# A change to a kernel

A Trainium2 kernel in raw Bass for eight cores. Each change is traced through the code before it is run; then its result is given, and at the end why.

## The inputs

From the reference program:

~~~python
D_MODEL = 1024
BATCH = 16
SEQ = 4096
DEPTH = 4
N_META = 16
HEAD_DIM = 64
N_Q_HEADS = D_MODEL // HEAD_DIM
N_KV_HEADS = N_Q_HEADS // 4
GQA_GROUP = N_Q_HEADS // N_KV_HEADS
QKV_WIDTH = (N_Q_HEADS + 2 * N_KV_HEADS) * HEAD_DIM
WINDOW = 128
BLOCK = WINDOW
ROPE_THETA = 10000.0
LRU_WIDTH = D_MODEL
LRU_BLOCKS = 4
LRU_BLOCK_W = LRU_WIDTH // LRU_BLOCKS
CONV_W = 4
LRU_C = 8.0
D_FF = 256 * (-(-(8 * D_MODEL) // (3 * 256)))
N_ATTN_LAYERS = (DEPTH + 1) // 2
N_LRU_LAYERS = DEPTH // 2
ALPHA = (2.0 * DEPTH) ** 0.25
BETA = (8.0 * DEPTH) ** -0.25
LN_EPS = 1e-5
kernel_name = 'hybrid_swa_sink_rglru_deepnorm_meta'
def setup_inputs(seed: int = 0) -> dict:
    key = jax.random.key(seed)
    ks = jax.random.split(key, 20)
    D = D_MODEL
    NA, NL = N_ATTN_LAYERS, N_LRU_LAYERS
    nrm = jax.random.normal
    x = nrm(ks[0], (BATCH, SEQ, D), jnp.float32)
    meta_tokens = nrm(ks[1], (N_META, D), jnp.float32)
    attn_w_qkv = nrm(ks[2], (NA, D, QKV_WIDTH), jnp.float32) * D ** -0.5
    attn_sinks = nrm(ks[3], (NA, N_Q_HEADS), jnp.float32)
    attn_w_o = nrm(ks[4], (NA, N_Q_HEADS * HEAD_DIM, D), jnp.float32) * (N_Q_HEADS * HEAD_DIM) ** -0.5 * BETA
    lru_w_in = nrm(ks[5], (NL, D, 2 * LRU_WIDTH), jnp.float32) * D ** -0.5
    lru_conv_w = nrm(ks[6], (NL, CONV_W, LRU_WIDTH), jnp.float32) * CONV_W ** -0.5
    lru_conv_b = 0.01 * nrm(ks[7], (NL, LRU_WIDTH), jnp.float32)
    lru_w_a = nrm(ks[8], (NL, LRU_BLOCKS, LRU_BLOCK_W, LRU_BLOCK_W), jnp.float32) * LRU_BLOCK_W ** -0.5
    lru_b_a = 0.01 * nrm(ks[9], (NL, LRU_BLOCKS, LRU_BLOCK_W), jnp.float32)
    lru_w_i = nrm(ks[10], (NL, LRU_BLOCKS, LRU_BLOCK_W, LRU_BLOCK_W), jnp.float32) * LRU_BLOCK_W ** -0.5
    lru_b_i = 0.01 * nrm(ks[11], (NL, LRU_BLOCKS, LRU_BLOCK_W), jnp.float32)
    a_c = jax.random.uniform(ks[12], (NL, LRU_WIDTH), jnp.float32, minval=0.9, maxval=0.999)
    a0 = a_c ** (1.0 / LRU_C)
    lru_lambda = jnp.log(a0) - jnp.log1p(-a0)
    lru_w_out = nrm(ks[13], (NL, LRU_WIDTH, D), jnp.float32) * LRU_WIDTH ** -0.5 * BETA
    ffn_w_gate_up = nrm(ks[14], (DEPTH, D, 2 * D_FF), jnp.float32) * D ** -0.5
    ffn_w_down = nrm(ks[15], (DEPTH, D_FF, D), jnp.float32) * D_FF ** -0.5 * BETA
    ln_mix_g = 1.0 + 0.05 * nrm(ks[16], (DEPTH, D), jnp.float32)
    ln_mix_b = 0.05 * nrm(ks[17], (DEPTH, D), jnp.float32)
    ln_ffn_g = 1.0 + 0.05 * nrm(ks[18], (DEPTH, D), jnp.float32)
    ln_ffn_b = 0.05 * nrm(ks[19], (DEPTH, D), jnp.float32)
    return {'x': x, 'meta_tokens': meta_tokens,
            'attn_w_qkv': attn_w_qkv, 'attn_sinks': attn_sinks, 'attn_w_o': attn_w_o,
            'lru_w_in': lru_w_in, 'lru_conv_w': lru_conv_w, 'lru_conv_b': lru_conv_b,
            'lru_w_a': lru_w_a, 'lru_b_a': lru_b_a, 'lru_w_i': lru_w_i, 'lru_b_i': lru_b_i,
            'lru_lambda': lru_lambda, 'lru_w_out': lru_w_out,
            'ffn_w_gate_up': ffn_w_gate_up, 'ffn_w_down': ffn_w_down,
            'ln_mix_g': ln_mix_g, 'ln_mix_b': ln_mix_b, 'ln_ffn_g': ln_ffn_g, 'ln_ffn_b': ln_ffn_b}
~~~

## The kernel

This version passes the check below. Parts that the changes do not touch are left out, as marked.

~~~python
import numpy as np
from contextlib import ExitStack
import concourse.bass as bass
import concourse.mybir as mybir
from concourse.bass_utils import run_bass_kernel_spmd
F32 = mybir.dt.float32
BF16 = mybir.dt.bfloat16
AF = mybir.ActivationFunctionType
ALU = mybir.AluOpType
TNAME = {AF.Tanh: "Tanh", AF.Exp: "Exp", AF.Ln: "Ln", AF.Sqrt: "Sqrt", AF.Gelu_apprx_tanh: "Gelu"}
D = 1024
KC = 8
DFF = 2816
FC = 22
HC = 11
NMETA = 16
DEPTH = 4
NLAY = 4
ALPHA = (2.0 * DEPTH) ** 0.25
EPS = 1e-5
OFF = 4
M0 = OFF
R0 = OFF + NMETA
CH = 512
NB = CH // 128
W = R0 + CH
SLOT = 2048
ORDER = [0, 4, 1, 5, 2, 6, 3, 7, 8, 12, 9, 13, 10, 14, 11, 15]
class Res:
    __slots__ = ("w", "r", "psum", "tw", "te", "tr")
    def __init__(self, psum=False):
        self.w = None
        self.r = {}
        self.psum = psum
        self.tw = 0.0
        self.te = ""
        self.tr = {}
class Eng:
    def __init__(self, name, eng, sem):
        self.name, self.eng, self.sem, self.cnt, self.seen = name, eng, sem, 0, {}
        self.t = 0.0
        self.busy = 0.0
class DSem:
    def __init__(self, key, sem):
        self.key, self.sem, self.cnt = key, sem, 0
def units(c0, c1):
# ... lines 47 to 54 left out
class Buf:
    def __init__(self, t, nk):
        self.t = t
        self.res = [[Res() for _ in range(NB + 1)] for _ in range(nk)]
    def rs(self, k, c0, c1):
        return [self.res[k][u] for u in units(c0, c1)]
    def rsk(self, ks, c0, c1):
        return [self.res[k][u] for k in ks for u in units(c0, c1)]
TABS = {"Tanh": (0, 11), "Exp": (0, 6), "Ln": (5, 6), "Sqrt": (3,), "Gelu": (11,)}
LAT = 0.07
MODEL = []
WIN = 72
class Atom:
    __slots__ = ("en", "items", "preds", "succ", "done", "idx", "filler", "mark", "bank")
    def __init__(self, en, idx, filler):
        self.en, self.idx, self.filler = en, idx, filler
        self.items, self.preds, self.succ = [], set(), []
        self.done, self.mark, self.bank = False, None, None
class Flow:
    def __init__(self, gen):
        self.gen, self.pending, self.lw, self.lr = gen, [], {}, {}
        self.open, self.idx, self.filler = None, 0, False
        self.block, self.ended = None, False
    def new(self, en):
        at = Atom(en, self.idx, self.filler)
        self.idx += 1
        self.pending.append(at)
        return at
    def add(self, at, item):
        at.items.append(item)
        reads, writes = item[1], item[2]
# ... lines 86 to 107 left out
class Sched:
    def __init__(self, nc, es):
        self.nc = nc
        self.es = es
        self.E = {}
        for n, a in [("pe", nc.tensor), ("act", nc.scalar), ("dve", nc.vector), ("pool", nc.gpsimd), ("sp", nc.sync)]:
            self.E[n] = Eng(n, a, es.enter_context(nc.semaphore("s_" + n)))
        self.nds = 0
        self.cur = None
        self.tab = -1
        self.dmat = 0.0
        self.turn = {}
    def dsem(self):
        self.nds += 1
        return DSem("d%d" % self.nds, self.es.enter_context(self.nc.semaphore("d%d" % self.nds)))
# ... lines 123 to 155 left out
    def op(self, en, fn, reads=(), writes=(), inc=True, dur=0.7, tab=None, bank=None, glue=False):
        item = (fn, reads, writes, inc, dur, tab, None)
        f = self.cur
        if f is None:
            at = Atom(en, 0, False)
            at.items.append(item)
            self.commit(at)
            return
        at = f.open
        if not (en == "pe" and at is not None and (glue or (at.bank == bank and len(at.items) < 4))):
            at = f.new(en)
            at.bank = bank
        f.open = at if en == "pe" else None
        f.add(at, item)
    def dma(self, qn, ds, parts, reads=(), writes=(), kb=256):
        item = (parts, reads, writes, True, kb, None, ds)
        f = self.cur
        if f is None:
            at = Atom(qn, 0, False)
            at.items.append(item)
            self.commit(at)
            return
        f.open = None
        f.add(f.new(qn), item)
# ... lines 180 to 209 left out
        for fn, reads, writes, inc, dur, tab, ds in at.items:
# ... lines 211 to 223 left out
        for i, (fn, reads, writes, inc, dur, tab, ds) in enumerate(at.items):
# ... lines 225 to 257 left out
        at.done = True
        for x in at.succ:
            x.preds.discard(at)
    def fill(self, f):
        while not f.ended and len(f.pending) < WIN:
            if f.block is not None:
                if self.turn.get(f.block[0], 0) < f.block[1]:
                    return
                f.block = None
            self.cur = f
            try:
                v = next(f.gen)
            except StopIteration:
                f.ended = True
                v = None
            if v is not None:
                if v[0] == "acquire":
                    f.block = (v[1], v[2])
                elif v[0] == "release":
                    self.marker(v[1])
                    f.filler = False
                else:
                    f.filler = v[1]
            f.open = None
            self.cur = None
    def run(self, flows):
        while True:
            best = None
            marked = False
            for f in flows:
                self.fill(f)
                f.pending = [a for a in f.pending if not a.done]
                for at in f.pending:
                    if at.preds:
                        continue
                    if at.mark is not None:
                        self.commit(at)
                        marked = True
                        break
                    t = self.estimate(at)
                    if best is None or t < best[0] - 1e-6:
                        best = (t, at)
            if marked:
                continue
            if best is None:
                assert all(f.ended and not f.pending for f in flows)
                return
            self.commit(best[1])
class Ring:
    def __init__(self, S, slots, scr, scr_r):
        self.S, self.slots, self.scr, self.scr_r = S, slots, scr, scr_r
        self.seq = []
        self.issued = 0
        self.used = 0
    def _issue(self):
        pid, cols, src, cast = self.seq[self.issued]
        t, r, ld, st, cd = self.slots[self.issued % len(self.slots)]
# ... lines 315 to 323 left out
        pid, cols, src, cast = self.seq[self.used]
        t, r, ld, st, cd = self.slots[self.used % n]
# ... lines 326 to 329 left out
def split(U, first):
    n = (U * 128 + NMETA + CH - 1) // CH
    sizes = [U // n] * n
    order = list(range(1, n, 2)) + list(range((n - 1) // 2 * 2, -1, -2)) if first else (
        list(range(0, n, 2)) + list(range(n // 2 * 2 - 1, 0, -2)))
    for i in order[:U % n]:
        sizes[i] += 1
    return [(sum(sizes[:i]), sizes[i]) for i in range(n)]
class Stream:
    def place(self, c, block):
        self.u0, self.nu = block
        self.meta = self.s == 0 and c == 0
        self.c0 = M0 if self.meta else R0
        self.c1 = R0 + 128 * self.nu
        self.p0 = 0 if self.meta else NMETA + 128 * self.u0
    def __init__(self, s, h, hb, banks):
        self.s, self.h, self.hb, self.banks, self.bi = s, h, hb, banks, 0
    def bank(self, lo=0, hi=4):
        self.bi += 1
        return self.banks[lo + self.bi % (hi - lo)]
def build(NSEQ, SEQ, layers):
    T = NMETA + SEQ
    nc = bass.Bass("TRN2", target_bir_lowering=False, dynamic_dma_scratch_size=4096)
    dt = lambda name, shape: nc.dram_tensor(name, shape, F32, kind="ExternalInput").ap()
    hin = dt("hin", [NSEQ, D, T])
    hout = nc.dram_tensor("hout", [NSEQ, D, T], F32, kind="ExternalOutput").ap()
# ... lines 356 to 367 left out
    def flat(ap, cols):
        return lambda t: [(t[:, 0:cols], ap)]
    npc = [0]
    def number(pieces):
        out = []
        for cols, src in pieces:
            out.append((npc[0], cols, src))
            npc[0] += 1
        return out
    ffn_pieces, mix_pieces = [], []
# ... lines 378 to 388 left out
        ffn_pieces.append(number([(2048, flat(wgu_d[l, jj], 2048)) for jj in range(FC)] +
                                 [(HC * 128, flat(wdn_d[l, m, hh], HC * 128)) for m in range(KC) for hh in range(2)]))
    scr = nc.dram_tensor("wscr", [npc[0], 128, SLOT], BF16, kind="Internal").ap()
    scr_r = [Res() for _ in range(npc[0])]
    with ExitStack() as es:
        S = Sched(nc, es)
        sb = lambda name, shape, d=F32: es.enter_context(nc.sbuf_tensor(name, shape, d))
        banks = [(es.enter_context(nc.psum_tensor("ps%d" % i, [128, 512], F32)), Res(True), i) for i in range(8)]
        streams = []
        for s in range(NSEQ):
            streams.append(Stream(s, Buf(sb("h%d" % s, [128, KC, W]), KC), Buf(sb("hb%d" % s, [128, KC, W], BF16), KC),
                                  banks[4 * s:4 * s + 4]))
        actf_b = Buf(sb("actf", [128, FC, W], BF16), FC)
        actm = Buf(sb("actm", [128, 16, W], BF16), 16)
        fring = Ring(S, [(sb("wf%d" % i, [128, SLOT], BF16), Res(), S.dsem(), S.dsem(), S.dsem()) for i in range(5)], scr, scr_r)
        mring = Ring(S, [(sb("wm%d" % i, [128, SLOT], BF16), Res(), S.dsem(), S.dsem(), S.dsem()) for i in range(3)], scr, scr_r)
        prm = sb("prm_s", [128, 272])
        prm_r = Res()
        cst = sb("cst_s", [128, 1536], BF16)
        cst_r = Res()
        ident = cst[:, 0:128]
        perm = cst[:, 128:256]
        onesD = cst[:, 256:384]
# ... lines 412 to 415 left out
        drv_r = Res()
        sgt = sb("sgt", [128, 2, 512])
        sgt_r = [Res() for _ in range(2)]
        lnz = sb("lnz", [128, 2 * NSEQ, 512])
        lnz_r = [Res() for _ in range(2 * NSEQ)]
        lnst = sb("lnst", [128, 2, 512])
        lnst_r = [Res(), Res()]
        lnsq = sb("lnsq", [128, 4, 512], BF16)
        lnsq_r = [Res() for _ in range(4)]
        xbr = sb("xbr", [128, 4, 512], BF16)
        xbr_r = [Res() for _ in range(4)]
# ... lines 427 to 432 left out
        hst = sb("hst", [128, NSEQ, 2, KC])
        hst_r = [[[Res() for _ in range(KC)] for _ in range(2)] for _ in range(NSEQ)]
        chist = sb("chist", [128, NSEQ, 2, KC, 4], BF16)
        chist_r = [[Res() for _ in range(2)] for _ in range(NSEQ)]
        dg = sb("dg", [128, 4, 1024], BF16)
        dg_r = [Res() for _ in range(32)]
        arena = sb("arena", [128, 12288])
        aprev = [[]]
        def ares(acur, c0, c1):
            r = Res()
            for a0, a1, o in aprev[0]:
                if a0 < c1 and a1 > c0:
                    for t in list(o.r.values()) + ([o.w] if o.w is not None else []):
                        x = r.r.get(t[0])
                        if x is None or x[2] < t[2]:
                            r.r[t[0]] = t
                    for k, v in list(o.tr.items()) + [(o.te, o.tw)]:
                        r.tr[k] = max(r.tr.get(k, 0.0), v)
            acur.append((c0, c1, r))
            return r
        ld_ds = [[S.dsem() for _ in range(KC)] for _ in range(NSEQ)]
        st_ds = [[S.dsem() for _ in range(KC)] for _ in range(NSEQ)]
        c_ds = S.dsem()
        c2_ds = S.dsem()
        rp_ds = S.dsem()
        lnc = [0] * NSEQ
        lnk = [0] * NSEQ
        def free(ap):
            n = 1
            for x in list(ap.shape)[1:]:
                n *= x
            return n
        def mm(bk, p0, p1, n, lhsT, rhs, start, stop, reads, inc=None, glue=False, dur=None):
            S.op("pe", lambda e: e.matmul(bk[0][p0:p1, 0:n], lhsT, rhs, start=start, stop=stop),
                 reads=reads, writes=[bk[1]], inc=(stop if inc is None else inc),
                 dur=max(n / 2400.0, 0.105) if dur is None else dur, bank=bk[2], glue=glue)
        def actf(out, in_, func, reads, writes, bias=None, scale=None):
            kw = {}
            d = 0.2 + free(out) * 0.00076
            if bias is not None:
                kw["bias"] = bias
                d += 0.0 if isinstance(bias, float) else 0.1
            if scale is not None:
                kw["scale"] = scale
                d += 0.0 if isinstance(scale, float) else 0.1
            tab = TNAME.get(func)
            S.op("act", lambda e: e.activation(out, in_, func, **kw), reads=reads, writes=writes, dur=d, tab=tab)
        def tt(out, a, b, op, reads, writes, eng="dve", rate=0.00122):
            S.op(eng, lambda e: e.tensor_tensor(out, a, b, op), reads=reads, writes=writes,
                 dur=0.07 + free(out) * (rate if eng == "dve" else 0.00245))
        def stt(out, a, sc, b, op0, op1, reads, writes):
            S.op("dve", lambda e: e.scalar_tensor_tensor(out, a, sc, b, op0, op1), reads=reads, writes=writes,
                 dur=0.07 + free(out) * 0.00122)
        def tsc(out, a, s1, s2, op0, op1, reads, writes, eng="dve"):
            if op1 is None:
                S.op(eng, lambda e: e.tensor_scalar(out, a, s1, None, op0), reads=reads, writes=writes,
                     dur=0.12 + free(out) * 0.00122)
            else:
                S.op(eng, lambda e: e.tensor_scalar(out, a, s1, s2, op0, op1), reads=reads, writes=writes,
                     dur=0.12 + free(out) * 0.00127)
        def cpy(out, a, reads, writes):
            S.op("dve", lambda e: e.tensor_copy(out, a), reads=reads, writes=writes, dur=0.07 + free(out) * 0.00122)
        def pcol(i):
            return prm[:, i:i + 1]
        S.dma("sp", c_ds, [(prm[:], prm_d)], writes=[prm_r])
# ... lines 498 to 518 left out
        class Stats:
            def __init__(self, st):
                self.st = st
                self.bm, self.be = st.banks[0], st.banks[1]
                self.q = []
                self.i = 0
            def produced(self, m):
                h = self.st.h
                c0, c1 = self.st.c0, self.st.c1
                n = c1 - c0
                sl = 2 * self.st.s + lnc[self.st.s] % 2
                lnc[self.st.s] += 1
                hr = h.rs(m, c0, c1)
                actf(xbr[:, sl, 0:n], h.t[:, m, c0:c1], AF.Copy, hr, [xbr_r[sl]])
                actf(lnsq[:, sl, 0:n], h.t[:, m, c0:c1], AF.Square, hr, [lnsq_r[sl]])
                self.q.append(sl)
            def flush(self, keep):
                while len(self.q) > keep:
                    sl = self.q.pop(0)
                    i = self.i
                    self.i = i + 1
                    n = self.st.c1 - self.st.c0
                    mm(self.bm, 0, 128, n, onesD, xbr[:, sl, 0:n], i == 0, i == KC - 1, [xbr_r[sl], cst_r], inc=True)
                    mm(self.be, 0, 128, n, onesD, lnsq[:, sl, 0:n], i == 0, i == KC - 1, [lnsq_r[sl], cst_r], inc=True)
        def ln_s2(q, bm, be, n, eps):
            actf(lnst[:, q, 0:n], bm[0][:, 0:n], AF.Square, [bm[1]], [lnst_r[q]])
            tt(lnst[:, q, 0:n], be[0][:, 0:n], lnst[:, q, 0:n], ALU.subtract, [be[1], lnst_r[q]], [lnst_r[q]])
            actf(lnst[:, q, 0:n], lnst[:, q, 0:n], AF.Ln, [lnst_r[q]], [lnst_r[q]], bias=eps)
            actf(be[0][:, 0:n], lnst[:, q, 0:n], AF.Exp, [lnst_r[q]], [be[1]], scale=-0.5)
        def ln_s3(st, c0, c1, bm, br, gi, bi, k, want_hb):
            h, hb = st.h, st.hb
            n = c1 - c0
# ... lines 551 to 559 left out
            tsc(h.t[:, k, c0:c1], lnz[:, q, 0:n], pcol(gi + k), pcol(bi + k), ALU.mult, ALU.add,
                [lnz_r[q], prm_r], hr, eng="pool")
        def ln_tail(st, gi, bi, eps, want_hb=True):
            bm, be = st.banks[0], st.banks[1]
            ln_s2(st.s, bm, be, st.c1 - st.c0, eps)
            yield None
            for k in range(KC):
                ln_s3(st, st.c0, st.c1, bm, be, gi, bi, k, want_hb)
                yield None
        def ffn(st, l):
            h, hb = st.h, st.hb
            subs = [(st.c0, st.c1)]
            for j in range(FC):
                t, r = fring.next()
                wg = t[:, 0:1024].rearrange("p (k n) -> p k n", k=KC)
                wu = t[:, 1024:2048].rearrange("p (k n) -> p k n", k=KC)
                for (c0, c1) in subs:
                    n = c1 - c0
                    bg, bu = st.bank(), st.bank()
                    for k in range(KC):
                        mm(bg, 0, 128, n, wg[:, k, :], hb.t[:, k, c0:c1], k == 0, k == KC - 1, [r] + hb.rs(k, c0, c1))
                    q = j % 2
                    actf(sgt[:, q, 0:n], bg[0][:, 0:n], AF.Tanh, [bg[1]], [sgt_r[q]], scale=0.5)
                    stt(sgt[:, q, 0:n], sgt[:, q, 0:n], 1.0, bg[0][:, 0:n], ALU.add, ALU.mult,
                        [sgt_r[q], bg[1]], [sgt_r[q]])
                    yield None
                    for k in range(KC):
                        mm(bu, 0, 128, n, wu[:, k, :], hb.t[:, k, c0:c1], k == 0, k == KC - 1, [r] + hb.rs(k, c0, c1))
                    tt(actf_b.t[:, j, c0:c1], sgt[:, q, 0:n], bu[0][:, 0:n], ALU.mult, [sgt_r[q], bu[1]],
                       actf_b.rs(j, c0, c1))
                    yield None
            acc = Stats(st)
            for m in range(KC):
                bks = {}
                for hh in range(2):
                    t, r = fring.next()
                    wd = t[:, 0:HC * 128].rearrange("p (j n) -> p j n", j=HC)
                    for (c0, c1) in subs:
                        n = c1 - c0
                        if hh == 0:
                            bks[c0] = st.bank(2, 4)
                        bk = bks[c0]
                        for jj in range(HC):
                            j = hh * HC + jj
                            mm(bk, 0, 128, n, wd[:, jj, :], actf_b.t[:, j, c0:c1], j == 0, j == FC - 1,
                               [r] + actf_b.rs(j, c0, c1), inc=(jj == HC - 1))
                        if hh == 1:
                            if m == KC - 1 and (c0, c1) == subs[-1]:
                                yield ("release", "F")
                            hr = h.rs(m, c0, c1)
                            stt(h.t[:, m, c0:c1], h.t[:, m, c0:c1], 2.0 * ALPHA, bk[0][:, 0:n], ALU.mult, ALU.add,
                                hr + [bk[1]], hr)
                            acc.produced(m)
                    if hh == 0:
                        acc.flush(0)
                    yield None
            acc.flush(0)
            yield None
        def out_proj(st, gi, bi, eps, scale):
            h, hb = st.h, st.hb
            subs = [(st.c0, st.c1)]
            acc = Stats(st)
            for m in range(KC):
                if m % 2 == 0:
                    t, r = mring.next()
                    wv = t[:, 0:2048].rearrange("p (k n) -> p k n", k=KC)
                for (c0, c1) in subs:
                    n = c1 - c0
                    mh = m % 2
                    bk = st.bank(2, 4)
                    for k in range(KC):
                        mm(bk, 0, 128, n, wv[:, k, mh * 128:(mh + 1) * 128], hb.t[:, k, c0:c1],
                           k == 0, k == KC - 1, [r] + hb.rs(k, c0, c1))
                    if m == KC - 1 and (c0, c1) == subs[-1]:
                        yield ("release", "M")
                    hr = h.rs(m, c0, c1)
                    stt(h.t[:, m, c0:c1], h.t[:, m, c0:c1], scale * ALPHA, bk[0][:, 0:n], ALU.mult, ALU.add,
                        hr + [bk[1]], hr)
                    acc.produced(m)
                yield None
                acc.flush(1)
            acc.flush(0)
            yield None
            yield from ln_tail(st, gi, bi, eps)
        def attention(st, l, c):
# ... lines 645 to 648 left out
            CW, CE = 128 * nu, st.c1
# ... lines 650 to 654 left out
            V = a16[:, 1024:2048].rearrange("p (b n) -> p b n", b=NB)
# ... lines 656 to 722 left out
                for s2 in range(1, NSEQ):
                    cpy(kcar[:, s2, j, :, 0:16], kcar[:, 0, j, :, 0:16], [kcar_r[0][j][0]], [kcar_r[s2][j][0]])
                    cpy(vcar[0:16, s2, j, 0, :], vcar[0:16, 0, j, 0, :], [vcar_r[0][j][0]], [vcar_r[s2][j][0]])
            def keygroups(u, pair):
                gs = []
                for half in range(2):
                    g = 2 * pair + half
                    lo, hi = 64 * half, 64 * half + 64
                    vs = slice(g * 64, (g + 1) * 64)
                    kg = [(kcar[lo:hi, s, j, pair, 0:128], kcar_r[s][j], vcar[:, s, j, 0, vs],
                           [vcar_r[s][j][0]], 16, 1 if u == 0 else None)]
                    b = u - 1
                    if b == 0 and c > 0:
                        kg.append((kcar[lo:hi, s, j, pair, 16:144], [kcar_r[s][j][1]],
                                   vcar[:, s, j, 1, vs], [vcar_r[s][j][1]], 128, 0))
                    elif b > 0:
                        kg.append((kT[lo:hi, pair, (b - 1) * 128:b * 128], [kT_r[pair][b - 1]],
                                   V[:, b - 1, vs], [V_r[b - 1]], 128, 0))
                    if u > 0:
                        kg.append((kT[lo:hi, pair, b * 128:(b + 1) * 128], [kT_r[pair][b]],
                                   V[:, b, vs], [V_r[b]], 128, 1))
                    gs.append(kg)
                return list(zip(*gs))
# ... lines 746 to 748 left out
            def geom(u):
                return (M0, 16) if u == 0 else (R0 + 128 * (u - 1), 128)
            def scores(u, pair, kgs):
                ua, nq = geom(u)
                N = 4 * nq
# ... lines 754 to 778 left out
            def pv(u, pair, ex, first, last):
                ua, nq = geom(u)
                N = 4 * nq
                for half in range(2):
                    E_, Er, vap, vres, nk = ex[half]
                    mm(bo, 64 * half, 64 * half + 64, N, vap, E_[:, 0:N], first, last, vres + [Er], inc=False,
                       glue=half == 1, dur=0.03 if half else 0.03 + N / 2400.0)
                for half in range(2):
                    E_, Er, vap, vres, nk = ex[half]
                    mm(bd, 64 * half, 64 * half + 64, N, ones16 if nk == 16 else ones64, E_[:, 0:N], first, last,
                       [cst_r, Er], inc=(half == 1), glue=True, dur=0.03 if half else 0.03 + N / 2400.0)
            ncnt = [0]
            def norm(u, pair):
                ua, nq = geom(u)
                N = 4 * nq
                q = ncnt[0] % 2
                ncnt[0] += 1
                sk = drv[:, 32 + j * 8 + pair * 4:32 + j * 8 + pair * 4 + 4]
                skb = bass.AP(sk.tensor, sk.offset, [list(sk.ap[0]), [1, 4], [0, nq]])
                d3 = dn[:, q, 0:N].rearrange("p (a b) -> p a b", a=4)
                tt(d3, skb, bd[0][:, 0:N].rearrange("p (a b) -> p a b", a=4), ALU.add, [bd[1], drv_r], [dn_r[q]])
                actf(dn[:, q, 0:N], dn[:, q, 0:N], AF.Ln, [dn_r[q]], [dn_r[q]])
                actf(dn[:, q, 0:N], dn[:, q, 0:N], AF.Exp, [dn_r[q]], [dn_r[q]], scale=-1.0)
                ores = hb.rsk(range(4 * pair, 4 * pair + 4), ua, ua + nq)
                tt(hb.t[:, 4 * pair:4 * pair + 4, ua:ua + nq],
                   d3, bo[0][:, 0:N].rearrange("p (a b) -> p a b", a=4), ALU.mult,
                   [bo[1], dn_r[q]], ores)
# ... lines 806 to 816 left out
                        yield None
            pv(*prev)
            norm(prev[0], prev[1])
            if c < len(st.blocks) - 1:
                actf(kcar[:, s, j, :, 16:144], kT[:, :, CW - 128:CW], AF.Copy,
                     [kT_r[0][nu - 1], kT_r[1][nu - 1]], [kcar_r[s][j][1]])
                actf(vcar[:, s, j, 1, :], V[:, nu - 1, :], AF.Copy, [V_r[nu - 1]], [vcar_r[s][j][1]])
# ... lines 824 to 826 left out
        def lru(st, l, c):
# ... lines 828 to 831 left out
            CW, CE = 128 * nu, st.c1
            subs = [(st.c0, st.c1)]
            acur = []
            pb = 128 + j * 64
            y = arena[:, 0:4096].rearrange("p (k n) -> p k n", k=KC)
            y_r = [ares(acur, 512 * i, 512 * i + 512) for i in range(KC)]
            yb = arena[:, 4096:5120].bitcast(BF16).rearrange("p (k n) -> p k n", k=4)
            yb_r = [ares(acur, 4096 + 256 * i, 4352 + 256 * i) for i in range(4)]
            tm = arena[:, 5120:12288].rearrange("p (s n) -> p s n", s=14)
            tm_r = [ares(acur, 5120 + 512 * i, 5632 + 512 * i) for i in range(14)]
            fc = st.c0
            cpy(actm.t[:, 8:16, fc - 3:fc], chist[:, s, j, :, 0:3], [chist_r[s][j]], actm.rsk(range(8, 16), fc - 3, fc))
            for oc in range(16):
# ... lines 845 to 848 left out
                for (c0, c1) in subs:
# ... lines 850 to 854 left out
                    ar = actm.rs(oc, c0, c1)
                    if oc < 8:
                        actf(actm.t[:, oc, c0:c1], bk[0][:, 0:n], AF.Gelu_apprx_tanh, [bk[1]], ar)
                        if True:
                            for i4 in range(4):
                                tap, k4 = i4, oc
                                tsc(dg[:, tap, k4 * 128:(k4 + 1) * 128], ident, pcol(pb + tap * 8 + k4), None,
                                    ALU.mult, None, [cst_r, prm_r], [dg_r[8 * tap + k4]])
                    else:
                        cpy(actm.t[:, oc, c0:c1], bk[0][:, 0:n], [bk[1]], ar)
                    yield None
# ... lines 866 to 873 left out
            tcnt = [0]
            def conv(k, c0, c1):
                n = c1 - c0
                bk = st.bank()
                for tap in range(4):
                    mm(bk, 0, 128, n, dg[:, tap, k * 128:(k + 1) * 128], actm.t[:, 8 + k, c0 - 3 + tap:c1 - 3 + tap],
                       tap == 0, tap == 3, [dg_r[8 * tap + k]] + actm.rs(8 + k, c0 - 3, c1))
                actf(y[:, k, 0:n], bk[0][:, 0:n], AF.Identity, [bk[1], prm_r], [y_r[k]], bias=pcol(pb + 32 + k))
                tsc(yb[:, k % 4, 0:n], bk[0][:, 0:n], pcol(pb + 32 + k), None, ALU.add, None, [bk[1], prm_r], [yb_r[k % 4]])
            def gates(k, c0, c1):
                n = c1 - c0
                kq = k % 4
                blk, mh = k // 2, k % 2
                br_, bi_ = st.bank(), st.bank()
                for g, bk in enumerate((br_, bi_)):
                    for kk in range(2):
                        yk = (2 * blk + kk) % 4
                        mm(bk, 0, 128, n, wg[g][:, blk, kk, mh * 128:(mh + 1) * 128], yb[:, yk, 0:n],
                           kk == 0, kk == 1, [ra if g == 0 else ri, yb_r[yk]])
                TH, TI = 8 + (tcnt[0] % 2), 10 + (tcnt[0] % 2)
                tcnt[0] += 1
                actf(tm[:, TH, 0:n], br_[0][:, 0:n], AF.Tanh, [br_[1], drv_r], [tm_r[TH]],
                     bias=drv[:, 64 + j * 8 + k:64 + j * 8 + k + 1], scale=0.5)
                actf(tm[:, TI, 0:n], bi_[0][:, 0:n], AF.Tanh, [bi_[1], drv_r], [tm_r[TI]],
                     bias=drv[:, 80 + j * 8 + k:80 + j * 8 + k + 1], scale=0.5)
                actf(tm[:, kq, 0:n], tm[:, TH, 0:n], AF.Exp, [tm_r[TH], drv_r], [tm_r[kq]],
                     bias=drv[:, j * 8 + k:j * 8 + k + 1], scale=drv[:, j * 8 + k:j * 8 + k + 1])
                tt(tm[:, 4 + kq, 0:n], tm[:, kq, 0:n], tm[:, kq, 0:n], ALU.mult, [tm_r[kq]], [tm_r[4 + kq]], eng="pool")
                stt(y[:, k, 0:n], tm[:, TI, 0:n], 1.0, y[:, k, 0:n], ALU.add, ALU.mult, [tm_r[TI], y_r[k]], [y_r[k]])
            def scan(k, c0, c1):
                n = c1 - c0
                kq = k % 4
                HS = 12 + (k % 2)
                tt(y[:, k, 0:n], y[:, k, 0:n], tm[:, 4 + kq, 0:n], ALU.mult, [y_r[k], tm_r[4 + kq]], [y_r[k]], eng="pool")
                S.op("dve", lambda e: e.tensor_tensor_scan(tm[:, HS, 0:n], tm[:, kq, 0:n], y[:, k, 0:n],
                                                           hst[:, s, j, k:k + 1], ALU.mult, ALU.add),
                     reads=[tm_r[kq], y_r[k], hst_r[s][j][k]], writes=[tm_r[HS]], dur=0.1 + n * 0.0033)
                cpy(hst[:, s, j, k:k + 1], tm[:, HS, n - 1:n], [tm_r[HS]], [hst_r[s][j][k]])
                if small:
                    for s2 in range(1, NSEQ):
                        cpy(hst[:, s2, j, k:k + 1], tm[:, HS, NMETA - 1:NMETA], [tm_r[HS]], [hst_r[s2][j][k]])
                tt(hb.t[:, k, c0:c1], tm[:, HS, 0:n], actm.t[:, k, c0:c1], ALU.mult,
                   [tm_r[HS]] + actm.rs(k, c0, c1), hb.rs(k, c0, c1))
            for (c0, c1) in sorted(subs):
                n = c1 - c0
                for kb in range(2):
# ... lines 920 to 934 left out
        def load_h(st, c):
            s, c0, c1 = st.s, st.c0, st.c1
            h, hb = st.h, st.hb
            for k in range(KC):
                S.dma("sp", ld_ds[s][k], [(h.t[:, k, c0:c1], hin[s, k * 128:(k + 1) * 128, st.p0:st.p0 + c1 - c0])],
                      writes=h.rs(k, c0, c1))
            yield None
            for k in range(KC):
                actf(hb.t[:, k, c0:c1], h.t[:, k, c0:c1], AF.Copy, h.rs(k, c0, c1), hb.rs(k, c0, c1))
                yield None
        def store_h(st, c):
            s = st.s
            p0 = NMETA + 128 * st.u0
            for k in range(KC):
                S.dma("sp", st_ds[s][k], [(hout[s, k * 128:(k + 1) * 128, p0:p0 + 128 * st.nu], st.h.t[:, k, R0:st.c1])],
                      reads=st.h.rs(k, R0, st.c1))
        def tail(st, c, l):
            yield from ln_tail(st, l * 32 + 16, l * 32 + 24, 4.0 * EPS, l < NLAY - 1)
            if l == NLAY - 1:
                yield None
                store_h(st, c)
                yield None
        for st in streams:
            st.blocks = split(SEQ // 128, st.s == 0)
        jobs = [(c, l) for c in range(len(streams[0].blocks)) for l in range(NLAY)]
        cast = lambda s, c: s == 0 and c == 0
        for i, (c, l) in enumerate(jobs):
            for s in range(NSEQ):
                mring.seq += [p + (cast(s, c),) for p in mix_pieces[l]]
                fring.seq += [p + (cast(s, c),) for p in ffn_pieces[l]]
        def sequence(st):
            for i, (c, l) in enumerate(jobs):
                if l == 0:
                    st.place(c, st.blocks[c])
                    yield from load_h(st, c)
                yield ("acquire", "M", NSEQ * i + st.s)
                if l % 2 == 0:
                    yield from attention(st, l, c)
                else:
                    yield from lru(st, l, c)
                yield ("acquire", "F", NSEQ * i + st.s)
                yield ("filler", True)
                yield from ffn(st, l)
                yield ("filler", False)
                yield from tail(st, c, l)
        S.run([Flow(sequence(st)) for st in streams])
        MODEL.append(({n: (e.t, e.busy) for n, e in S.E.items()}, S.dmat))
        for s in range(NSEQ):
            for k in range(KC):
                S.E["sp"].eng.wait_ge(st_ds[s][k].sem, st_ds[s][k].cnt)
    return nc
def _consts():
# ... lines 987 to 998 left out
    cst[:, 512:1024] = np.tile(mprev, (1, 4))
    cst[:, 1024:1536] = np.tile(mcur, (1, 4))
# ... lines 1001 to 1014 left out
def _vec(v):
    return np.ascontiguousarray(np.asarray(v, np.float32).reshape(8, 128).T)
# ... lines 1017 to 1025 left out
        for tap in range(4):
# ... lines 1027 to 1038 left out
    def tiles(w):
        n = w.shape[-1] // 256
        return np.ascontiguousarray(w.reshape(w.shape[0], KC, 128, n, 256).transpose(0, 3, 2, 1, 4).reshape(w.shape[0], n, 128, 2048))
    def gates(w):
        return np.ascontiguousarray(w.reshape(2, 4, 2, 128, 256).transpose(0, 3, 1, 2, 4).reshape(2, 128, 2048))
# ... lines 1044 to 1068 left out
LAYER_GROUPS = [[0, 1, 2, 3]]
def kernel(**inp):
    x = np.asarray(inp["x"], np.float32)
    B, SEQ, _ = x.shape
    ncores = 8
    NSEQ = B // ncores
    T = NMETA + SEQ
# ... lines 1076 to 1086 left out
        hT, _ = run_layers(hT, shared, grp, NSEQ, SEQ, ncores)
# ... lines 1088 to 1093 left out
~~~

## The check

Each version is built for the chip and then run in the instruction-level simulator with its race detector on. The run must end, and the outputs must be finite and agree with the reference within bounds. A version can fail by a data race, a semaphore race, a deadlock, NaN or inf, wrong values, a read of memory that it has not written, or a refusal by the build. The simulator fills memory that was never written with NaN and refuses most reads of bytes that still belong to an earlier tile.

## Change 1, to the kernel above

~~~diff
--- before.py
+++ after.py
@@ -25,6 +25,7 @@
 NB = CH // 128
 W = R0 + CH
 SLOT = 2048
+NY = 5
 ORDER = [0, 4, 1, 5, 2, 6, 3, 7, 8, 12, 9, 13, 10, 14, 11, 15]
 class Res:
     __slots__ = ("w", "r", "psum", "tw", "te", "tr")
@@ -281,9 +282,11 @@
             f.open = None
             self.cur = None
     def run(self, flows):
+        flows = list(flows)
         while True:
             best = None
             marked = False
+            flows = [f for f in flows if not f.ended or any(not a.done for a in f.pending)]
             for f in flows:
                 self.fill(f)
                 f.pending = [a for a in f.pending if not a.done]
@@ -330,22 +333,23 @@
 def split(U, first):
     n = (U * 128 + NMETA + CH - 1) // CH
     sizes = [U // n] * n
-    order = list(range(1, n, 2)) + list(range((n - 1) // 2 * 2, -1, -2)) if first else (
-        list(range(0, n, 2)) + list(range(n // 2 * 2 - 1, 0, -2)))
-    for i in order[:U % n]:
+    for i in range(1, 1 + U % n):
         sizes[i] += 1
     return [(sum(sizes[:i]), sizes[i]) for i in range(n)]
 class Stream:
-    def place(self, c, block):
+    def __init__(self, s, c, block, buf, b, banks):
+        self.b = b
+        self.s, self.banks, self.bi = s, banks, 0
+        self.h, self.hb = buf
+        self.lo = 0
         self.u0, self.nu = block
         self.meta = self.s == 0 and c == 0
         self.c0 = M0 if self.meta else R0
         self.c1 = R0 + 128 * self.nu
         self.p0 = 0 if self.meta else NMETA + 128 * self.u0
-    def __init__(self, s, h, hb, banks):
-        self.s, self.h, self.hb, self.banks, self.bi = s, h, hb, banks, 0
     def bank(self, lo=0, hi=4):
         self.bi += 1
+        lo = max(lo, self.lo)
         return self.banks[lo + self.bi % (hi - lo)]
 def build(NSEQ, SEQ, layers):
     T = NMETA + SEQ
@@ -394,10 +398,7 @@
         S = Sched(nc, es)
         sb = lambda name, shape, d=F32: es.enter_context(nc.sbuf_tensor(name, shape, d))
         banks = [(es.enter_context(nc.psum_tensor("ps%d" % i, [128, 512], F32)), Res(True), i) for i in range(8)]
-        streams = []
-        for s in range(NSEQ):
-            streams.append(Stream(s, Buf(sb("h%d" % s, [128, KC, W]), KC), Buf(sb("hb%d" % s, [128, KC, W], BF16), KC),
-                                  banks[4 * s:4 * s + 4]))
+        bufs = [(Buf(sb("h%d" % i, [128, KC, W]), KC), Buf(sb("hb%d" % i, [128, KC, W], BF16), KC)) for i in range(NSEQ + 1)]
         actf_b = Buf(sb("actf", [128, FC, W], BF16), FC)
         actm = Buf(sb("actm", [128, 16, W], BF16), 16)
         fring = Ring(S, [(sb("wf%d" % i, [128, SLOT], BF16), Res(), S.dsem(), S.dsem(), S.dsem()) for i in range(5)], scr, scr_r)
@@ -434,9 +435,7 @@
         hst_r = [[[Res() for _ in range(KC)] for _ in range(2)] for _ in range(NSEQ)]
         chist = sb("chist", [128, NSEQ, 2, KC, 4], BF16)
         chist_r = [[Res() for _ in range(2)] for _ in range(NSEQ)]
-        dg = sb("dg", [128, 4, 1024], BF16)
-        dg_r = [Res() for _ in range(32)]
-        arena = sb("arena", [128, 12288])
+        arena = sb("arena", [128, max(6784, 512 * NY + 6144)])
         aprev = [[]]
         def ares(acur, c0, c1):
             r = Res()
@@ -450,8 +449,8 @@
                         r.tr[k] = max(r.tr.get(k, 0.0), v)
             acur.append((c0, c1, r))
             return r
-        ld_ds = [[S.dsem() for _ in range(KC)] for _ in range(NSEQ)]
-        st_ds = [[S.dsem() for _ in range(KC)] for _ in range(NSEQ)]
+        ld_ds = [[S.dsem() for _ in range(KC)] for _ in range(NSEQ + 1)]
+        st_ds = [[S.dsem() for _ in range(KC)] for _ in range(NSEQ + 1)]
         c_ds = S.dsem()
         c2_ds = S.dsem()
         rp_ds = S.dsem()
@@ -526,11 +525,22 @@
                 h = self.st.h
                 c0, c1 = self.st.c0, self.st.c1
                 n = c1 - c0
-                sl = 2 * self.st.s + lnc[self.st.s] % 2
+                hr = h.rs(m, c0, c1)
+                z = 2 * self.st.s
+                if m < KC - 2:
+                    actf(lnz[:, z + m % 2, 0:n], h.t[:, m, c0:c1], AF.Square, hr, [lnz_r[z + m % 2]])
+                    if m % 2 == 0:
+                        return
+                sl = z + lnc[self.st.s] % 2
                 lnc[self.st.s] += 1
-                hr = h.rs(m, c0, c1)
-                actf(xbr[:, sl, 0:n], h.t[:, m, c0:c1], AF.Copy, hr, [xbr_r[sl]])
-                actf(lnsq[:, sl, 0:n], h.t[:, m, c0:c1], AF.Square, hr, [lnsq_r[sl]])
+                if m < KC - 2:
+                    tt(xbr[:, sl, 0:n], h.t[:, m - 1, c0:c1], h.t[:, m, c0:c1], ALU.add, h.rs(m - 1, c0, c1) + hr,
+                       [xbr_r[sl]], eng="pool")
+                    tt(lnsq[:, sl, 0:n], lnz[:, z, 0:n], lnz[:, z + 1, 0:n], ALU.add, [lnz_r[z], lnz_r[z + 1]],
+                       [lnsq_r[sl]], eng="pool")
+                else:
+                    actf(xbr[:, sl, 0:n], h.t[:, m, c0:c1], AF.Copy, hr, [xbr_r[sl]])
+                    actf(lnsq[:, sl, 0:n], h.t[:, m, c0:c1], AF.Square, hr, [lnsq_r[sl]])
                 self.q.append(sl)
             def flush(self, keep):
                 while len(self.q) > keep:
@@ -538,8 +548,8 @@
                     i = self.i
                     self.i = i + 1
                     n = self.st.c1 - self.st.c0
-                    mm(self.bm, 0, 128, n, onesD, xbr[:, sl, 0:n], i == 0, i == KC - 1, [xbr_r[sl], cst_r], inc=True)
-                    mm(self.be, 0, 128, n, onesD, lnsq[:, sl, 0:n], i == 0, i == KC - 1, [lnsq_r[sl], cst_r], inc=True)
+                    mm(self.bm, 0, 128, n, onesD, xbr[:, sl, 0:n], i == 0, i == KC // 2, [xbr_r[sl], cst_r], inc=True)
+                    mm(self.be, 0, 128, n, onesD, lnsq[:, sl, 0:n], i == 0, i == KC // 2, [lnsq_r[sl], cst_r], inc=True)
         def ln_s2(q, bm, be, n, eps):
             actf(lnst[:, q, 0:n], bm[0][:, 0:n], AF.Square, [bm[1]], [lnst_r[q]])
             tt(lnst[:, q, 0:n], be[0][:, 0:n], lnst[:, q, 0:n], ALU.subtract, [be[1], lnst_r[q]], [lnst_r[q]])
@@ -614,6 +624,8 @@
                         acc.flush(0)
                     yield None
             acc.flush(0)
+            if l == NLAY - 1:
+                yield ("release", "D%d" % st.s)
             yield None
         def out_proj(st, gi, bi, eps, scale):
             h, hb = st.h, st.hb
@@ -723,6 +735,9 @@
                 for s2 in range(1, NSEQ):
                     cpy(kcar[:, s2, j, :, 0:16], kcar[:, 0, j, :, 0:16], [kcar_r[0][j][0]], [kcar_r[s2][j][0]])
                     cpy(vcar[0:16, s2, j, 0, :], vcar[0:16, 0, j, 0, :], [vcar_r[0][j][0]], [vcar_r[s2][j][0]])
+            if c > 0 and l == 0:
+                yield ("acquire", "T%d" % s, c)
+                st.lo = 0
             def keygroups(u, pair):
                 gs = []
                 for half in range(2):
@@ -817,7 +832,7 @@
                         yield None
             pv(*prev)
             norm(prev[0], prev[1])
-            if c < len(st.blocks) - 1:
+            if c < nblk - 1:
                 actf(kcar[:, s, j, :, 16:144], kT[:, :, CW - 128:CW], AF.Copy,
                      [kT_r[0][nu - 1], kT_r[1][nu - 1]], [kcar_r[s][j][1]])
                 actf(vcar[:, s, j, 1, :], V[:, nu - 1, :], AF.Copy, [V_r[nu - 1]], [vcar_r[s][j][1]])
@@ -833,12 +848,14 @@
             subs = [(st.c0, st.c1)]
             acur = []
             pb = 128 + j * 64
-            y = arena[:, 0:4096].rearrange("p (k n) -> p k n", k=KC)
-            y_r = [ares(acur, 512 * i, 512 * i + 512) for i in range(KC)]
-            yb = arena[:, 4096:5120].bitcast(BF16).rearrange("p (k n) -> p k n", k=4)
-            yb_r = [ares(acur, 4096 + 256 * i, 4352 + 256 * i) for i in range(4)]
-            tm = arena[:, 5120:12288].rearrange("p (s n) -> p s n", s=14)
-            tm_r = [ares(acur, 5120 + 512 * i, 5632 + 512 * i) for i in range(14)]
+            y = arena[:, 0:512 * NY].rearrange("p (k n) -> p k n", k=NY)
+            y_r = [ares(acur, 512 * i, 512 * i + 512) for i in range(NY)]
+            b0 = 512 * NY
+            yb = arena[:, b0:b0 + 1024].bitcast(BF16).rearrange("p (k n) -> p k n", k=4)
+            yb_r = [ares(acur, b0 + 256 * i, b0 + 256 * i + 256) for i in range(4)]
+            b1 = b0 + 1024
+            tm = arena[:, b1:b1 + 5120].rearrange("p (s n) -> p s n", s=10)
+            tm_r = [ares(acur, b1 + 512 * i, b1 + 512 * i + 512) for i in range(10)]
             fc = st.c0
             cpy(actm.t[:, 8:16, fc - 3:fc], chist[:, s, j, :, 0:3], [chist_r[s][j]], actm.rsk(range(8, 16), fc - 3, fc))
             for oc in range(16):
@@ -855,11 +872,6 @@
                     ar = actm.rs(oc, c0, c1)
                     if oc < 8:
                         actf(actm.t[:, oc, c0:c1], bk[0][:, 0:n], AF.Gelu_apprx_tanh, [bk[1]], ar)
-                        if True:
-                            for i4 in range(4):
-                                tap, k4 = i4, oc
-                                tsc(dg[:, tap, k4 * 128:(k4 + 1) * 128], ident, pcol(pb + tap * 8 + k4), None,
-                                    ALU.mult, None, [cst_r, prm_r], [dg_r[8 * tap + k4]])
                     else:
                         cpy(actm.t[:, oc, c0:c1], bk[0][:, 0:n], [bk[1]], ar)
                     yield None
@@ -874,12 +886,13 @@
             tcnt = [0]
             def conv(k, c0, c1):
                 n = c1 - c0
-                bk = st.bank()
-                for tap in range(4):
-                    mm(bk, 0, 128, n, dg[:, tap, k * 128:(k + 1) * 128], actm.t[:, 8 + k, c0 - 3 + tap:c1 - 3 + tap],
-                       tap == 0, tap == 3, [dg_r[8 * tap + k]] + actm.rs(8 + k, c0 - 3, c1))
-                actf(y[:, k, 0:n], bk[0][:, 0:n], AF.Identity, [bk[1], prm_r], [y_r[k]], bias=pcol(pb + 32 + k))
-                tsc(yb[:, k % 4, 0:n], bk[0][:, 0:n], pcol(pb + 32 + k), None, ALU.add, None, [bk[1], prm_r], [yb_r[k % 4]])
+                xr = actm.rs(8 + k, c0 - 3, c1)
+                tsc(y[:, k % NY, 0:n], actm.t[:, 8 + k, c0 - 3:c1 - 3], pcol(pb + k), pcol(pb + 32 + k), ALU.mult, ALU.add,
+                    xr + [prm_r], [y_r[k % NY]])
+                for tap in range(1, 4):
+                    stt(y[:, k % NY, 0:n], actm.t[:, 8 + k, c0 - 3 + tap:c1 - 3 + tap], pcol(pb + tap * 8 + k), y[:, k % NY, 0:n],
+                        ALU.mult, ALU.add, xr + [prm_r, y_r[k % NY]], [y_r[k % NY]])
+                actf(yb[:, k % 4, 0:n], y[:, k % NY, 0:n], AF.Copy, [y_r[k % NY]], [yb_r[k % 4]])
             def gates(k, c0, c1):
                 n = c1 - c0
                 kq = k % 4
@@ -890,30 +903,30 @@
                         yk = (2 * blk + kk) % 4
                         mm(bk, 0, 128, n, wg[g][:, blk, kk, mh * 128:(mh + 1) * 128], yb[:, yk, 0:n],
                            kk == 0, kk == 1, [ra if g == 0 else ri, yb_r[yk]])
-                TH, TI = 8 + (tcnt[0] % 2), 10 + (tcnt[0] % 2)
+                TI = 8 + (tcnt[0] % 2)
                 tcnt[0] += 1
-                actf(tm[:, TH, 0:n], br_[0][:, 0:n], AF.Tanh, [br_[1], drv_r], [tm_r[TH]],
+                actf(tm[:, kq, 0:n], br_[0][:, 0:n], AF.Tanh, [br_[1], drv_r], [tm_r[kq]],
                      bias=drv[:, 64 + j * 8 + k:64 + j * 8 + k + 1], scale=0.5)
                 actf(tm[:, TI, 0:n], bi_[0][:, 0:n], AF.Tanh, [bi_[1], drv_r], [tm_r[TI]],
                      bias=drv[:, 80 + j * 8 + k:80 + j * 8 + k + 1], scale=0.5)
-                actf(tm[:, kq, 0:n], tm[:, TH, 0:n], AF.Exp, [tm_r[TH], drv_r], [tm_r[kq]],
+                actf(tm[:, kq, 0:n], tm[:, kq, 0:n], AF.Exp, [tm_r[kq], drv_r], [tm_r[kq]],
                      bias=drv[:, j * 8 + k:j * 8 + k + 1], scale=drv[:, j * 8 + k:j * 8 + k + 1])
                 tt(tm[:, 4 + kq, 0:n], tm[:, kq, 0:n], tm[:, kq, 0:n], ALU.mult, [tm_r[kq]], [tm_r[4 + kq]], eng="pool")
-                stt(y[:, k, 0:n], tm[:, TI, 0:n], 1.0, y[:, k, 0:n], ALU.add, ALU.mult, [tm_r[TI], y_r[k]], [y_r[k]])
+                stt(y[:, k % NY, 0:n], tm[:, TI, 0:n], 1.0, y[:, k % NY, 0:n], ALU.add, ALU.mult, [tm_r[TI], y_r[k % NY]], [y_r[k % NY]])
             def scan(k, c0, c1):
                 n = c1 - c0
                 kq = k % 4
-                HS = 12 + (k % 2)
-                tt(y[:, k, 0:n], y[:, k, 0:n], tm[:, 4 + kq, 0:n], ALU.mult, [y_r[k], tm_r[4 + kq]], [y_r[k]], eng="pool")
-                S.op("dve", lambda e: e.tensor_tensor_scan(tm[:, HS, 0:n], tm[:, kq, 0:n], y[:, k, 0:n],
+                hs, hs_r = y[:, k % NY, :], y_r[k % NY]
+                tt(y[:, k % NY, 0:n], y[:, k % NY, 0:n], tm[:, 4 + kq, 0:n], ALU.mult, [y_r[k % NY], tm_r[4 + kq]], [y_r[k % NY]], eng="pool")
+                S.op("dve", lambda e: e.tensor_tensor_scan(hs[:, 0:n], tm[:, kq, 0:n], y[:, k % NY, 0:n],
                                                            hst[:, s, j, k:k + 1], ALU.mult, ALU.add),
-                     reads=[tm_r[kq], y_r[k], hst_r[s][j][k]], writes=[tm_r[HS]], dur=0.1 + n * 0.0033)
-                cpy(hst[:, s, j, k:k + 1], tm[:, HS, n - 1:n], [tm_r[HS]], [hst_r[s][j][k]])
+                     reads=[tm_r[kq], y_r[k % NY], hst_r[s][j][k]], writes=[hs_r], dur=0.1 + n * 0.0033)
+                cpy(hst[:, s, j, k:k + 1], hs[:, n - 1:n], [hs_r], [hst_r[s][j][k]])
                 if small:
                     for s2 in range(1, NSEQ):
-                        cpy(hst[:, s2, j, k:k + 1], tm[:, HS, NMETA - 1:NMETA], [tm_r[HS]], [hst_r[s2][j][k]])
-                tt(hb.t[:, k, c0:c1], tm[:, HS, 0:n], actm.t[:, k, c0:c1], ALU.mult,
-                   [tm_r[HS]] + actm.rs(k, c0, c1), hb.rs(k, c0, c1))
+                        cpy(hst[:, s2, j, k:k + 1], hs[:, NMETA - 1:NMETA], [hs_r], [hst_r[s2][j][k]])
+                tt(hb.t[:, k, c0:c1], hs[:, 0:n], actm.t[:, k, c0:c1], ALU.mult,
+                   [hs_r] + actm.rs(k, c0, c1), hb.rs(k, c0, c1))
             for (c0, c1) in sorted(subs):
                 n = c1 - c0
                 for kb in range(2):
@@ -936,7 +949,7 @@
             s, c0, c1 = st.s, st.c0, st.c1
             h, hb = st.h, st.hb
             for k in range(KC):
-                S.dma("sp", ld_ds[s][k], [(h.t[:, k, c0:c1], hin[s, k * 128:(k + 1) * 128, st.p0:st.p0 + c1 - c0])],
+                S.dma("sp", ld_ds[st.b][k], [(h.t[:, k, c0:c1], hin[s, k * 128:(k + 1) * 128, st.p0:st.p0 + c1 - c0])],
                       writes=h.rs(k, c0, c1))
             yield None
             for k in range(KC):
@@ -946,40 +959,51 @@
             s = st.s
             p0 = NMETA + 128 * st.u0
             for k in range(KC):
-                S.dma("sp", st_ds[s][k], [(hout[s, k * 128:(k + 1) * 128, p0:p0 + 128 * st.nu], st.h.t[:, k, R0:st.c1])],
+                S.dma("sp", st_ds[st.b][k], [(hout[s, k * 128:(k + 1) * 128, p0:p0 + 128 * st.nu], st.h.t[:, k, R0:st.c1])],
                       reads=st.h.rs(k, R0, st.c1))
         def tail(st, c, l):
             yield from ln_tail(st, l * 32 + 16, l * 32 + 24, 4.0 * EPS, l < NLAY - 1)
             if l == NLAY - 1:
-                yield None
+                yield ("release", "T%d" % st.s)
                 store_h(st, c)
                 yield None
-        for st in streams:
-            st.blocks = split(SEQ // 128, st.s == 0)
-        jobs = [(c, l) for c in range(len(streams[0].blocks)) for l in range(NLAY)]
+        plan = [split(SEQ // 128, q == 0) for q in range(NSEQ)]
+        nblk = len(plan[0])
         cast = lambda s, c: s == 0 and c == 0
-        for i, (c, l) in enumerate(jobs):
-            for s in range(NSEQ):
-                mring.seq += [p + (cast(s, c),) for p in mix_pieces[l]]
-                fring.seq += [p + (cast(s, c),) for p in ffn_pieces[l]]
-        def sequence(st):
-            for i, (c, l) in enumerate(jobs):
-                if l == 0:
-                    st.place(c, st.blocks[c])
-                    yield from load_h(st, c)
-                yield ("acquire", "M", NSEQ * i + st.s)
+        for c in range(nblk):
+            for l in range(NLAY):
+                for s in range(NSEQ):
+                    mring.seq += [p + (cast(s, c),) for p in mix_pieces[l]]
+                    fring.seq += [p + (cast(s, c),) for p in ffn_pieces[l]]
+        def block(st, c, n):
+            if n > NSEQ:
+                yield ("acquire", "H", n - NSEQ)
+            yield from load_h(st, c)
+            if c > 0:
+                yield ("acquire", "D%d" % st.s, c)
+                st.lo = 2
+            for l in range(NLAY):
+                turn = NSEQ * (c * NLAY + l) + st.s
+                yield ("acquire", "M", turn)
                 if l % 2 == 0:
                     yield from attention(st, l, c)
                 else:
                     yield from lru(st, l, c)
-                yield ("acquire", "F", NSEQ * i + st.s)
+                yield ("acquire", "F", turn)
                 yield ("filler", True)
                 yield from ffn(st, l)
                 yield ("filler", False)
                 yield from tail(st, c, l)
-        S.run([Flow(sequence(st)) for st in streams])
+            yield ("release", "H")
+        flows = []
+        for c in range(nblk):
+            for s in range(NSEQ):
+                n = NSEQ * c + s
+                st = Stream(s, c, plan[s][c], bufs[n % (NSEQ + 1)], n % (NSEQ + 1), banks[4 * s:4 * s + 4])
+                flows.append(Flow(block(st, c, n)))
+        S.run(flows)
         MODEL.append(({n: (e.t, e.busy) for n, e in S.E.items()}, S.dmat))
-        for s in range(NSEQ):
+        for s in range(NSEQ + 1):
             for k in range(KC):
                 S.E["sp"].eng.wait_ge(st_ds[s][k].sem, st_ds[s][k].cnt)
     return nc
~~~

### Trace

1. Hunks in order.
 - `NY = 5` is added.
 - `run` copies and filters the flow list.
 - `split` gives the extra units to indices from 1 on.
 - `Stream` becomes one object per block, with `lo` and a buffer index `b`; `bank` clamps `lo`.
 - Three (h, hb) buffers in place of two.
 - `dg` is removed; `arena` is 512*5+6144 = 8704 columns.
 - `ld_ds` and `st_ds` grow to three sets.
 - `Stats.produced` pairs chunks 0 to 5 through `lnz`; `flush` stops at `KC // 2`.
 - New releases "D", "T", "H" and their acquires.
 - lru: `y` has 5 slots, `tm` 10, conv moves to DVE, the scan runs in place.
 - `sequence` becomes `block`, one flow per block.

2. `split` with SEQ = 4096: U = 32, n = (4096+16+511)//512 = 9, U//n = 3, remainder 5. Sizes are [3,4,4,4,4,4,3,3,3], sum 32, for both sequences. The meta block spans columns 4 to 404, n = 400. The largest has 4 units, R0+512 = 532 = W. All fit one bank, and `nblk` = 9 for both.

3. Does the mean still close its PSUM group? Pushes come at m = 1, 3, 5 (pairs), 6 and 7: five, so i runs 0 to 4 and `i == KC // 2` is i = 4, the last. Chunk coverage is 0+1, 2+3, 4+5, 6, 7, each once. At m = 0 the early `return` leaves `q` empty, and `flush` then does nothing. In `out_proj`, `flush(1)` leaves at most one slot queued before the next push takes the other of two, so none is overwritten before its matmul is emitted. Square of chunk 2 overwrites `lnz[z]` after the pool add; both name `lnz_r[z]`. Pool operands are all SBUF, as the Trainium skill's PSUM page demands of GpSimd.

4. Can the block after next share `lnz`, `lnst`, banks 0 and 1 with a tail still running? For block c+1 of a sequence, `Stats` first runs in `out_proj`, behind `yield ("acquire", "T%d" % s, c)`; "T" is released by the previous tail after all `ln_s3` calls. The count is c after block c-1, matching the c asked for. Between D and T the new block has `st.lo = 2`, so `bank()` gives 2+bi%2, banks 2 and 3. "D" follows the last `acc.flush(0)`, when the old block is done with banks 2 and 3 apart from reads that carry their bank resource. How far a marker waits on earlier atoms is in unseen `marker`; M and F already rest on it.

5. With only two banks until T, could `rope_a`/`rope_b` hold three open? Those lines are left out; nothing printed shows a third.

6. Do the turns deadlock? n = 0 and 1 start freely; n = 2 takes buffer 2 without H, then waits for D0 ≥ 1, released by block 0 in its layer 3 FFN. M turn for n = 2, layer 0, is 2*4+0 = 8, needing block 1's layer 3 release, turn 7. T0 comes from block 0's own tail, which waits for nothing of n = 2. n = 3 needs H ≥ 1, n = 4 H ≥ 2, the last, n = 17, H ≥ 15: each is served by earlier flows, and earlier flows never wait for later ones. Ring sequences are in (c, l, s) order, the same as the turns.

7. H counts rather than names the finished block. n = 3 reuses buffer 0, so block 0 must be the first to release. Block 1's final FFN starts only after block 0's F release; it then has 22 gate/up pairs and 16 down groups against block 0's short tail. `run` commits by earliest estimate, so block 0's tail is committed far ahead. At n = 4, buffer 1 with H ≥ 2 holds likewise. A wrong order is not excluded by a line, but the lengths leave little room.

8. Buffer reuse: load into `h` for n+3 has `writes=h.rs(...)`, and the store of n has `reads=st.h.rs(...)`, so the load waits for the store. Each `ld_ds[b][k]` and `st_ds[b][k]` therefore has one DMA in flight, the condition the Trainium skill's DMA page sets for one semaphore per slot. The final wait covers three sets, all used.

9. Conv: tap t reads columns c0-3+t onward with `pcol(pb + tap * 8 + k)`, bias `pb + 32 + k` added once in tap 0: the same sum. The two pointer scalars are both fp32 from `prm`. Columns c0-3 to c0 are written by the printed `chist` copy first. `y` is fp32 and `yb` a copy of it, written before `gates`.

10. Slots: `y[k % 5]` puts k = 5 on slot 0, k = 6 on 1, k = 7 on 2. Is conv(5) emitted before scan(0)? The calling lines, 920 to 934, are left out. What is printed: `yb[k % 4]` forces conv(4) after gates(0) and gates(1), and `tm[:, kq]` forces gates(4) after scan(0) in the passing code. The `kb` loop of two fits four k at a time, in which at most four `y` slots live at once. Five then suffice.

11. `tm`: kq 0 to 3, 4+kq up to 7, TI 8 and 9: ten slots. Tanh result and its Exp share slot kq, same addresses, each element read before written. The scan writes `y` over its own data1, again at identical addresses, in fp32; `tensor_tensor_scan` takes two SBUF streams, and the VectorE overlap warning concerns partial overlap in 2-port modes. `hst` copies and the final product read `hs_r`. The meta copy takes `hs[:, 15]`, still the scan result.

12. Space. The third buffer adds 8*532*6 = 25536 bytes; `dg` frees 8192 and the arena 3584*4 = 14336. Net growth is 3008 bytes per partition. Printed tensors: buffers 76608, actf 23408, actm 17024, rings 32768, prm 1088, cst 3072, sgt 4096, lnz 8192, lnst, lnsq and xbr 12288, hst and chist 384, arena 34816; sum 213744. With 4096 of scratch, about 225,100 of the 229376 leaves about 11,400 for drv, the carries and other left-out tensors. Carries of the printed shape are about 6400. The total cannot be formed, but it looks close and tuned: `NY` costs 2048 each.

13. Semaphores: 5+24+24+24+3 = 80, below the 256 on the core, of which some are reserved. The `run` filter drops only ended flows with all atoms done; the assert holds on an empty list.

14. Weighing: no printed line breaks an order, a count or an operand rule. The riskiest new access is the next block's attention on the same four banks while the old tail reads banks 0 and 1; `st.lo = 2` until the T acquire closes it. Residual doubts are the unseen space, the rope bank count and the `y` slot order. The forecast is a pass.

Verdict before the run: it passes the check (chance of passing: 82 in 100).

### Result

The version passed the check. It also gave the right result on a Trainium2 chip.

## Why change 1 passed

A near version failed with a semaphore race:

~~~text
SemaphoreRace: SP (I-105) increments semaphore 129:d25 from 16 to 32 and is not ordered after Activation (I-116)'s wait for it >= 16, which can be met by SP (I-87) (incremented it to 16) and also by this update: on hardware the wait may pass after either.
~~~

From that version to this one:

~~~diff
--- before.py
+++ after.py
@@ -338,5 +338,6 @@
     return [(sum(sizes[:i]), sizes[i]) for i in range(n)]
 class Stream:
-    def __init__(self, s, c, block, buf, banks):
+    def __init__(self, s, c, block, buf, b, banks):
+        self.b = b
         self.s, self.banks, self.bi = s, banks, 0
         self.h, self.hb = buf
@@ -449,6 +450,6 @@
             acur.append((c0, c1, r))
             return r
-        ld_ds = [[S.dsem() for _ in range(KC)] for _ in range(NSEQ)]
-        st_ds = [[S.dsem() for _ in range(KC)] for _ in range(NSEQ)]
+        ld_ds = [[S.dsem() for _ in range(KC)] for _ in range(NSEQ + 1)]
+        st_ds = [[S.dsem() for _ in range(KC)] for _ in range(NSEQ + 1)]
         c_ds = S.dsem()
         c2_ds = S.dsem()
@@ -949,5 +950,5 @@
             h, hb = st.h, st.hb
             for k in range(KC):
-                S.dma("sp", ld_ds[s][k], [(h.t[:, k, c0:c1], hin[s, k * 128:(k + 1) * 128, st.p0:st.p0 + c1 - c0])],
+                S.dma("sp", ld_ds[st.b][k], [(h.t[:, k, c0:c1], hin[s, k * 128:(k + 1) * 128, st.p0:st.p0 + c1 - c0])],
                       writes=h.rs(k, c0, c1))
             yield None
@@ -959,5 +960,5 @@
             p0 = NMETA + 128 * st.u0
             for k in range(KC):
-                S.dma("sp", st_ds[s][k], [(hout[s, k * 128:(k + 1) * 128, p0:p0 + 128 * st.nu], st.h.t[:, k, R0:st.c1])],
+                S.dma("sp", st_ds[st.b][k], [(hout[s, k * 128:(k + 1) * 128, p0:p0 + 128 * st.nu], st.h.t[:, k, R0:st.c1])],
                       reads=st.h.rs(k, R0, st.c1))
         def tail(st, c, l):
@@ -999,9 +1000,9 @@
             for s in range(NSEQ):
                 n = NSEQ * c + s
-                st = Stream(s, c, plan[s][c], bufs[n % (NSEQ + 1)], banks[4 * s:4 * s + 4])
+                st = Stream(s, c, plan[s][c], bufs[n % (NSEQ + 1)], n % (NSEQ + 1), banks[4 * s:4 * s + 4])
                 flows.append(Flow(block(st, c, n)))
         S.run(flows)
         MODEL.append(({n: (e.t, e.busy) for n, e in S.E.items()}, S.dmat))
-        for s in range(NSEQ):
+        for s in range(NSEQ + 1):
             for k in range(KC):
                 S.E["sp"].eng.wait_ge(st_ds[s][k].sem, st_ds[s][k].cnt)
~~~

The easiest break is the load of a third block. Blocks 0 and 1 take buffers 0 and 1, and n = 2 (sequence 0, c = 1) takes buffer 2 without waiting, since `if n > NSEQ` is false. That buffer has no earlier reader, so nothing holds its load back.

The near version still used `ld_ds[s][k]`. By creation order d25 is `ld_ds[0][0]`: the two rings take d1 to d24. The message shows one SP DMA (I-87) raising it to 16 and another (I-105) to 32, while Activation's wait for 16 (I-116) is unordered with the second. Only sequence 0's loads of chunk 0 use that semaphore, so these are the loads of blocks 0 and 2; the waiting instruction reads block 0's chunk, likely the Copy into `hb`. The wait could then pass on the wrong load's increments. The Trainium skill's DMA page gives the rule too: one semaphore per in-flight slot, not per stream.

Here `ld_ds[st.b][k]` follows the buffer. Its next increment comes from block n + 3, whose load has `writes=h.rs(k, c0, c1)` on the same `h`. It must wait for that buffer's readers, the Activation copy among them, so the earlier wait is already met. In the kernel before the change, one `h` per sequence gave `ld_ds[s][k]` the same protection.

The trace in hindsight. The forecast was right. Step 8 decided it: the semaphore index follows the buffer, and `writes=h.rs(...)` orders reuse. It argued from one DMA in flight and did not name the Activation wait that the increment also follows; step 14 ranked another access as riskiest.

Step 6 is false in "earlier flows never wait for later ones": block 0 at layer 1 needs turn 2, which block 1's turn 1 must release. The turns still rise without a cycle.

Step 7's H order rested on lengths; steps 5 and 10 rested partly on left-out lines, step 4 on the unseen marker. The pass settles space, the rope banks and the `y` slots for this build.

To carry over. When buffers start to rotate over more slots than streams, check that each DMA semaphore is indexed by the buffer whose reuse dependency orders its next increment after the earlier waits on it, or after the increments that those waits count.
